# A change to a kernel

A Trainium2 kernel in Tile. Each change is traced through the code before it is run; then its result is given, and at the end why.

## The inputs

From the reference program:

~~~python
D_MODEL = 1024
BATCH = 1
SEQ = 512
DEPTH = 1
HEAD_DIM = 64
N_HEADS_A = 8
N_HEADS_B = 8
N_HEADS = N_HEADS_A + N_HEADS_B
D_A = N_HEADS_A * HEAD_DIM
D_B = N_HEADS_B * HEAD_DIM
D_MIX = D_A + D_B
N_IDX_HEADS = 4
IDX_DIM = 64
TOPK_MAX = 256
DIL_PATTERNS = ((128, 1), (512, 4), (2048, 16))
BLOCK = 128
N_BUCKETS = 32
MAX_DISTANCE = 128
EPS = 1e-6
SPLITS = (D_A, D_A, D_A, D_A, N_IDX_HEADS * IDX_DIM, IDX_DIM, N_IDX_HEADS, D_B, D_B, D_B, D_B)
D_IN = sum(SPLITS)
N_HEADS_2 = 8
N_KV = 2
GROUP = N_HEADS_2 // N_KV
ROT_DIM = HEAD_DIM // 4
ROPE_THETA = 500000.0
CMP_BLOCK = 32
CMP_STRIDE = 16
CMP_HIDDEN = 4 * HEAD_DIM
SEL_BLOCK = 64
SEL_TOPK = 16
WINDOW = 512
Q_BLOCK = 128
N_NSA_BRANCHES = 3
ATTN_WIDTH = N_HEADS_2 * HEAD_DIM
KV_WIDTH = N_KV * HEAD_DIM
POOL_WIDTH = 512
POOL_WINDOWS = (2, 4, 8, 16)
POOL_GROUP = POOL_WIDTH // len(POOL_WINDOWS)
D_FF = 4 * D_MODEL
IN_WIDTH = sum(IN_SIZES)
NEG_INF = -1e30
FORCE_SCORE = 1e4
_drawn_inputs = setup_inputs
def setup_inputs(seed=0):
    out = dict(first_inputs(seed))
    for name, value in second_inputs(seed + 1).items():
        if name != "x":
            out[name + "_2"] = value
    return out
def setup_inputs(seed=0):
    import zlib
    import numpy as np
    out = dict(_drawn_inputs(seed))
    spreads = {}
    factors = {'norm_gain': 5.57,
     'rel_bias': 6.114,
     'q_norm_a': 8.0,
     'k_norm_a': 8.0,
     'q_norm_b': 8.0,
     'k_norm_b': 8.0,
     'cmp_pe_k_2': 64.0,
     'cmp_pe_v_2': 64.0,
     'norm_mix_2': 8.0,
     'cmp_k_w1_2': 8.0,
     'cmp_k_w2_2': 8.0,
     'cmp_v_w1_2': 8.0,
     'cmp_v_w2_2': 8.0,
     'w_branch_attn_2': 8.0,
     'pool_scale_2': 25.301,
     'norm_mlp_2': 37.083}
    for name, (base, spread) in spreads.items():
        noise = np.random.default_rng([zlib.crc32(name.encode()), seed]).standard_normal(out[name].shape)
        drawn = base * np.exp(spread * noise) if base else spread * noise
        out[name] = __import__('jax').numpy.asarray(drawn.astype(out[name].dtype))
    for name, factor in factors.items():
        out[name] = (out[name] * factor).astype(out[name].dtype)
    return out
~~~

## The kernel

This version passes the check below. Parts that the changes do not touch are left out, as marked.

~~~python
# ... lines 1 to 3 stand in the diff
import concourse.bass as bass
import concourse.tile as tile
from concourse import mybir
F32 = mybir.dt.float32
F32R = mybir.dt.float32r
I32 = mybir.dt.int32
AF = mybir.ActivationFunctionType
OP = mybir.AluOpType
AX = mybir.AxisListType
PSUM = bass.MemoryType.PSUM
DRAM = bass.MemoryType.DRAM
S = 512
D = 1024
KD = D // 128
NB = S // 128
EPS = 1e-6
BIG = 1e30
TOPK = 128
# ... lines 22 to 28 stand in the diff
    k, _ = w.shape
    w3 = w.reshape(k // 128, 128, -1)
    parts, offs, off = [], [], 0
    for cols, kk in groups:
        sub = w3[:, :, cols]
        units = []
        for k0 in range(0, k // 128, kk):
            u = np.ascontiguousarray(sub[k0:k0 + kk].transpose(1, 0, 2))
            parts.append(u.reshape(-1))
            units.append((off, k0, kk, len(cols)))
            off += u.size
        offs.append(units)
# ... lines 41 to 43 left out
def _groups_1():
    o = dict(qa=0, ka=512, va=1024, za=1536, qi=2048, ki=2304, wi=2368, qb=2372, kb=2884, vb=3396, zb=3908)
    g = [("idx", _r(o["qi"], 324), 2)]
    for s in "ba":
        for p in range(4):
            g.append((f"qk{s}{p}", _r(o["q" + s] + 128 * p, 128) + _r(o["k" + s] + 128 * p, 128), 4))
        for p in range(2):
            g.append((f"v{s}{p}", _r(o["v" + s] + 256 * p, 256), 4))
            g.append((f"z{s}{p}", _r(o["z" + s] + 256 * p, 256), 4))
# ... lines 53 to 70 left out
def _consts():
    hot = np.zeros((32, NVEC), np.float32)
    add = np.full((16, NVEC), BIG, np.float32)
# ... lines 74 to 94 left out
    strip = np.where(384 + np.arange(128)[:, None] - np.arange(512)[None, :] >= 0, 0.0, BIG).astype(np.float32)
# ... lines 96 to 106 left out
def _program(ctx, tc, nc, ap, units, out):
    consts = ctx.enter_context(tc.tile_pool(name="consts", bufs=1))
    wp = ctx.enter_context(tc.tile_pool(name="wp", bufs=3))
    xp = ctx.enter_context(tc.tile_pool(name="xp", bufs=1))
    ps = ctx.enter_context(tc.tile_pool(name="ps", bufs=1, space=PSUM))
    dp = ctx.enter_context(tc.tile_pool(name="dp", bufs=1, space=DRAM))
    def bank(tag):
        return ps.tile([128, 512], F32, name=tag, tag=tag, bufs={"g": 3, "s": 2, "pt": 2, "av": 1}[tag])
    def mm(o, lhsT, rhs, start, stop):
        nc.tensor.matmul(o, lhsT, rhs, start=start, stop=stop, skip_group_check=True)
    def tr(o, in_, n=128):
        nc.tensor.transpose(o, in_, ident[:n, :n])
    def act(o, i, f=AF.Copy, **kw):
        nc.scalar.activation(o, i, f, **kw)
    def stt(o, a, s, b, op0, op1, eng=None):
        (eng or nc.vector).scalar_tensor_tensor(o, a, s, b, op0=op0, op1=op1)
    def tt(o, a, b, op, eng=None):
        (eng or nc.vector).tensor_tensor(o, a, b, op=op)
    def ts(o, a, s1, s2=None, op0=OP.mult, op1=None, eng=None):
        if op1 is None:
            (eng or nc.vector).tensor_scalar(o, a, s1, None, op0=op0)
        else:
            (eng or nc.vector).tensor_scalar(o, a, s1, s2, op0=op0, op1=op1)
    def split(h, l, src, eng=None):
        act(h, src)
        tt(l, src, view(h), OP.subtract, eng)
    def wload(name, unit, hi="act", lo="pool"):
        off, k0, kk, cols = unit
        n = kk * cols
        raw = wp.tile([128, 1024], F32, name="wr", tag="wr", bufs=2)
        src = ap[name]
        nc.sync.dma_start(raw[:, :n], bass.AP(tensor=src.tensor, offset=src.offset + off, ap=[[n, 128], [1, n]]))
        wh = wp.tile([128, 1024], F32R, name="wh", tag="wh", bufs=3)
        wl = wp.tile([128, 1024], F32R, name="wl", tag="wl", bufs=3)
        if hi == "act":
            act(wh[:, :n], raw[:, :n])
        else:
            nc.vector.tensor_copy(wh[:, :n], raw[:, :n])
        if lo == "pool":
            tt(wl[:, :n], raw[:, :n], view(wh[:, :n]), OP.subtract, nc.gpsimd)
        else:
# ... lines 148 to 182 stand in the diff
            if hook:
                hook(u)
            k0, kk, wh, wl = wload(name, u, **conv)
            for c in range(nch):
                sl = slice(c * 128, (c + 1) * 128)
                for k in range(kk):
                    st = iu == 0 and k == 0
                    en = iu == len(us) - 1 and k == kk - 1
# ... lines 191 to 196 stand in the diff
            evac(c, banks[c])
    def rsqrt(y, m, tmp):
        ts(y.bitcast(I32), m.bitcast(I32), -0.5, 1597463007.0, OP.mult, OP.add)
        for _ in range(3):
# ... lines 201 to 206 stand in the diff
        return t
    def tok_stats(ssum, rs_t, rs_b):
        b = bank("pt")
        for i in range(NB):
            mm(b[:, i:i + 1], ssum[:, i * 128:(i + 1) * 128], ones, True, True)
        m = consts.tile([128, NB], F32, name="st_m", tag="st_m")
        y = rs_t
        tmp = consts.tile([128, NB], F32, name="st_t", tag="st_t")
        ts(m, b[:, :NB], 1.0 / D, EPS, OP.mult, OP.add)
        rsqrt(y, m, tmp)
        if rs_b is not None:
            b2 = bank("pt")
            for i in range(NB):
                tr(b2[:, i * 128:(i + 1) * 128], y[:, i:i + 1].to_broadcast([128, 128]))
            act(rs_b, b2)
    XH = [xp.tile([128, S], F32R, name=f"xh{k}", tag=f"xh{k}") for k in range(KD)]
    XL = [xp.tile([128, S], F32R, name=f"xl{k}", tag=f"xl{k}") for k in range(KD)]
# ... lines 224 to 229 left out
    x1_dram = dp.tile([128, KD, S], F32, name="x1_dram")
    vec_dram = dp.tile([16, NVEC], F32, name="vec_dram")
    p1 = ExitStack()
    sb = p1.enter_context(tc.tile_pool(name="p1", bufs=1))
    def T(shape, dt=F32, tag=None, bufs=1):
        return sb.tile(shape, dt, name=tag, tag=tag, bufs=bufs)
    ssum = T([128, S], tag="th")
    def load_x(k):
        xr = T([128, S], tag="mix", bufs=5)
        nc.sync.dma_start(xr, ap["xT"][:, k, :])
        act(XH[k], xr, scale=ng[:, k:k + 1])
        stt(XL[k], xr, ng[:, k:k + 1], view(XH[k]), OP.mult, OP.subtract)
        if k == 0:
            act(ssum, xr, AF.Square)
        else:
            sq = T([128, S], tag="z", bufs=3)
            act(sq, xr, AF.Square)
            tt(ssum, ssum, sq, OP.add, nc.gpsimd)
    def bias_vectors():
        hot = T([32, NVEC], tag="raw", bufs=2)
        nc.gpsimd.dma_start(hot, ap["hot"])
        vadd = T([16, NVEC], tag="vx", bufs=3)
        nc.gpsimd.dma_start(vadd, ap["add"])
        rbt = T([32, 16], tag="rbt")
        nc.gpsimd.dma_start(rbt, ap["rel_bias"])
        vec = T([16, NVEC], tag="vx", bufs=3)
        for c in range(2):
            b = bank("s")
            mm(b[:16, :320], rbt, hot[:, c * 320:(c + 1) * 320], True, True)
            tt(vec[:, c * 320:(c + 1) * 320], vadd[:, c * 320:(c + 1) * 320], b[:16, :320], OP.subtract)
        nc.gpsimd.dma_start(vec_dram, vec)
# ... lines 261 to 267 stand in the diff
        b = bank("s")
# ... lines 269 to 275 stand in the diff
        nc.vector.tensor_tensor_reduce(out=p[:, :n], in0=b[:, :n], in1=nbm, scale=1.0, scalar=3e38,
                                       op0=OP.add, op1=OP.min, accum_out=mx)
        sm = T([128, 1], tag="sm", bufs=4)
# ... lines 279 to 288 stand in the diff
        src = pt[:, :n].rearrange("p (j q) -> p j q", q=128)
        w = 256 if i == NB - 1 else 0
        lo = i * 128 - w
        dst = lambda t: t[:, lo:lo + n // 128 * PSTEP].rearrange("p (j q) -> p j q", q=PSTEP)[:, :, w:w + 128]
        act(dst(pth), src)
        tt(dst(ptl), src, view(dst(pth)), OP.subtract)
    def prob_tiles(T):
        ts_ = [T([128, PSIZE], F32R, tag=t) for t in ("pth", "ptl")]
        for t in ts_:
            nc.gpsimd.memset(view(t[:, 3 * PSTEP + 256:3 * PSTEP + 384]), 0.0)
        return ts_
    def av(o, vx, pth, ptl, start, stop):
        for j in range(NB):
            c = min(j * 128, 256)
# ... lines 303 to 308 stand in the diff
        act(tmp[a:a + 64], o[c:c + 64])
        tt(dst[a:a + 64], o[a:a + 64], tmp[a:a + 64], OP.add)
    def stack_q(qs, b, scale=None):
        for e, (o, x) in enumerate(((0, 64), (64, 0))):
            g = 1.0 if scale is None else scale if isinstance(scale, float) else scale[o:o + 64]
            act(qs[o:o + 64, e], b[o:o + 64], scale=g)
            stt(qs[x:x + 64, e], b[o:o + 64], g, view(qs[o:o + 64, e]), OP.mult, OP.subtract)
    def stack_k(kh, b, scale=None):
        for e, (o, x) in enumerate(((0, 64), (64, 0))):
            g = 1.0 if scale is None else scale[o:o + 64]
            act(kh[o:o + 64, e], b[o:o + 64], scale=g)
            nc.sync.dma_start(view(kh[x:x + 64, e]), view(kh[o:o + 64, e]))
    QI = [T([128, 2, S], F32R, tag="qs", bufs=3) for _ in range(2)]
    KIH = T([128, 2, S], F32R, tag="kh", bufs=3)
    KIL = T([128, S], F32R, tag="kl", bufs=3)
    wi = consts.tile([128, NB, 4], F32, name="wi")
    idx = T([128, NB, 324], tag="pth")
    def evac_idx(tb, o):
        act(idx[:, tb], o, scale=rs_t[:, tb:tb + 1])
        ts(wi[:, tb, :], idx[:, tb, 320:324], 1.0 / 16)
    gemm_t("w1", units["w1"]["idx"], XH, XL, evac_idx, hook=lambda u: [load_x(k) for k in range(u[1], u[1] + u[2])], tags=("s", "s", "pt", "av"),
           then=lambda: tok_stats(ssum, rs_t, rs_b), hi="dve", lo="dve")
    bias_vectors()
    for hp in range(2):
        b = bank("pt")
        for tb in range(1, NB):
            tr(b[:, tb * 128:(tb + 1) * 128], idx[:, tb, hp * 128:(hp + 1) * 128])
        stack_q(QI[hp][:, :, 128:], b[:, 128:])
    b = bank("av")
    for tb in range(NB):
        tr(b[:64, tb * 128:(tb + 1) * 128], idx[:, tb, 256:320])
    act(KIH[:64, 0], b[:64])
    act(KIH[64:, 0], b[:64])
    tt(KIL[:64], b[:64], view(KIH[:64, 0]), OP.subtract)
    tt(KIL[64:], b[:64], view(KIH[:64, 0]), OP.subtract)
    score = {}
    for i in range(1, NB):
        n = (i + 1) * 128
        score[i] = T([128, n], tag=f"sel{i}")
        for h in range(4):
            b = scores(QI[h // 2][:, h % 2, i * 128:(i + 1) * 128], KIH[:, 0], KIL, i, h % 2)
            r = T([128, S], tag="sb", bufs=3)
            act(r[:, :n], b[:, :n], AF.Relu)
            prev = score[i]
            if h == 0:
                prev = T([128, S], tag="nbm", bufs=2)[:, :n]
                ts(prev, cstrip[:, (3 - i) * 128:(3 - i) * 128 + n], -1.0, eng=nc.gpsimd)
# ... lines 356 to 365 stand in the diff
    ML = [T([128, S], F32R, tag=f"ml{c}") for c in range(8)]
# ... lines 367 to 373 stand in the diff
            sq = T([128, 2, 4, 64], tag="sq")
            tt(sq, raw[:, t:t + 2], raw[:, t:t + 2], OP.mult, nc.gpsimd)
            nc.vector.reduce_sum(m[:, 4 * t:4 * t + 8], sq.rearrange("p b h d -> p (b h) d"), axis=AX.X)
        ts(m, m, 1.0 / 64, EPS, OP.mult, OP.add)
        y = T([128, NB * 4], tag="qy", bufs=2)
# ... lines 379 to 404 stand in the diff
            VX[s, 2 * p2 + e] = vx[e]
        def evac(tb, o):
            o4 = o.rearrange("p (e h d) -> p e h d", e=2, h=2)
            for e in range(2):
# ... lines 409 to 415 stand in the diff
            Z[s, 2 * p2 + c] = z
            stt(z, o, 0.5, rs_b, OP.mult, OP.mult)
# ... lines 418 to 475 stand in the diff
        if c == 0:
            act(ssum, x, AF.Square)
        else:
# ... lines 479 to 495 stand in the diff
    def T(shape, dt=F32, tag=None, bufs=1):
        return sb2.tile(shape, dt, name=tag, tag=tag, bufs=bufs)
    rot_t = cload("rot_t", [128, NB, 32], sb2)
    rot_c = cload("rot_c", [64, 32], sb2)
    cmask = cload("cmask", [128, NB, 32], sb2)
    pe = cload("pe", [128, 2, 16], sb2)
    w2c = cload("w2c", [128, 2, 2, 64], sb2)
    def rope(x, rot, shape, full):
        a = T(full + [16], tag="ra")[:shape[0]]
        c = T(full + [16], tag="rb")[:shape[0]]
        bc = lambda u, v: rot(u, v).to_broadcast(shape + [v - u])
        tt(a, x(0, 16), bc(0, 16), OP.mult)
        tt(c[..., 0:8], x(8, 16), bc(16, 24), OP.mult)
        tt(c[..., 8:16], x(0, 8), bc(24, 32), OP.mult)
        tt(x(0, 16), a, c, OP.add)
    KCH = T([128, 2, 640], F32R, tag="kch")
    KCL = T([128, 2, 640], F32R, tag="kcl")
    nc.gpsimd.memset(view(KCH), 0.0)
    nc.gpsimd.memset(view(KCL), 0.0)
# ... lines 515 to 517 left out
    def evac_cv(s, o):
        z = T([128, 2, S // 2], tag="mix", bufs=4)
        for g in range(2):
            for j in range(2):
                sl = slice(g * 64, g * 64 + 64)
                tt(z[j * 64:j * 64 + 64, g], o[sl, j::2], rs_b[sl, j::2], OP.mult)
        zp = T([128, 16, 2, 32], tag="raw")
# ... lines 525 to 532 stand in the diff
            ms = slice(8 * half, 8 * half + 8)
            src = z[:, :, 8 * half:8 * half + 248].rearrange("p g (n m) -> p m g n", m=8)
            tt(zp[:, ms, :, :31], src, pe[:, s, ms, None, None].to_broadcast([128, 8, 2, 31]), OP.add)
        split(zh, zl, zp)
        ZP[s] = (zh, zl)
    def compress():
        for s in range(2):
            yield from compress_one(s, *ZP[s])
        while True:
            yield
    def compress_one(s, zh, zl):
        b = bank(("av", "s")[s])
        for u in units["cw1"][str(s)]:
            k0, kk, wh, wl = wload("cw1", u, lo="dve")
            for k in range(kk):
                h = zh[:, k0 + k].rearrange("p g n -> p (g n)")
                l = zl[:, k0 + k].rearrange("p g n -> p (g n)")
                mm(b[:64, :256], h, wh[:, k], k0 + k == 0, False)
                mm(b[:64, :256], h, wl[:, k], False, False)
                mm(b[:64, :256], l, wh[:, k], False, k0 + k == 15)
            yield
# ... lines 554 to 556 left out
        q = T([128, 256], tag="nl")[:64]
# ... lines 558 to 560 left out
        act(q, q, AF.Tanh, scale=math.sqrt(2.0 / math.pi))
# ... lines 562 to 568 left out
        if s == 0:
            for c in range(2):
                mm(b[:64, :64], ht[:, c].rearrange("p g n -> p (g n)"), w2c[:, 0, c], c == 0, c == 1)
            kc = T([128, 64], tag="kc")[:64]
            act(kc, b[:64, :64], scale=0.5)
            rope(lambda u, v: kc[:, u:v], lambda u, v: rot_c[:, u:v], [64], [128])
            b = bank("pt")
            tr(b[:64, :64], kc, 64)
            src = b[:64, :64].rearrange("p (g n) -> p g n", g=2)[:, :, None, :].to_broadcast([64, 2, 4, 32])
            dst = lambda t, o: t[o:o + 64].rearrange("p g (r c) -> p g r c", c=160)[..., 0:32]
            for o in (0, 64):
                act(dst(KCH, o), src)
            for o in (0, 64):
                tt(dst(KCL, o), src, view(dst(KCH, 0)), OP.subtract)
        else:
            rep = T([128, 2, 2, 4, 32], tag="sb", bufs=3)
            nc.vector.tensor_copy(rep, ht[:, :, :, None, :].to_broadcast([128, 2, 2, 4, 32]))
            for g in range(2):
                for c in range(2):
                    mm(b[:, g * 64:(g + 1) * 64], rep[:, c, g].rearrange("p r n -> p (r n)"), w2c[:, 1, c],
                       c == 0, c == 1)
            src = b[:, :128].rearrange("p (g d) -> p g d", g=2)
            act(VC[:, :, 0], src, scale=0.5)
            stt(VC[:, :, 1], src, 0.5, view(VC[:, :, 0]), OP.mult, OP.subtract)
    gemm_e("w2", units["w2"]["cv"], XH, XL, evac_cv, then=lambda: tok_stats(ssum, rs_t, rs_b))
    KH = T([128, 4, S], F32R, tag="kh")
    KL = T([128, 4, S], F32R, tag="kl")
    VX = T([128, NB, 4, 2, 64], F32R, tag="vx")
# ... lines 597 to 613 stand in the diff
            nc.sync.dma_start(view(KL[x:x + 64, 2 * p + e]), view(KL[o:o + 64, 2 * p + e]))
    def evac_v(tb, o):
        r = rs_t[:, tb:tb + 1]
        v = o[:, :256].rearrange("p (h d) -> p h d", h=4)
        act(VX[:, tb, :, 0, :], v, scale=r)
        stt(VX[:, tb, :, 1, :], v, r, view(VX[:, tb, :, 0, :]), OP.mult, OP.subtract)
        ts(gates[:, tb], o[:, 256:280], r)
    gemm_t("w2", units["w2"]["vv"], XH, XL, evac_v, hook=more, tags=("g", "g", "g", "s"))
# ... lines 622 to 641 stand in the diff
        nl = T([128, NB, 4, 32], tag="nl")
        f16 = lambda t: t.rearrange("p i r n -> p (i r) n")
        tt(nl, b.rearrange("p (i r n) -> p i r n", i=NB, r=4),
           cmask[:, :, None, :].to_broadcast([128, NB, 4, 32]), OP.add)
        mn = T([128, 16], tag="cmn")
        nc.vector.tensor_reduce(out=mn, in_=f16(nl), axis=AX.X, op=OP.min)
        ts(mn, mn, 1e29, None, OP.min)
        tt(f16(nl), f16(nl), mn[:, :, None].to_broadcast([128, 16, 32]), OP.subtract)
        act(nl, nl, AF.Exp, scale=-1.0)
        sm = T([128, 16], tag="csm")
        nc.vector.reduce_sum(sm, f16(nl), axis=AX.X)
        ts(sm, sm, 1e-30, None, OP.max)
        nc.vector.reciprocal(sm, sm)
# ... lines 655 to 692 stand in the diff
            u = T([128, S + 16], tag="th", bufs=3)
            nc.gpsimd.memset(u[:, :16], 0.0)
            tt(u[:, 16:], o, rs_b, OP.mult)
            cur = u
            for k in range(g + 1):
                sh = 1 << k
                nx = T([128, S + 16], tag="th", bufs=3)
                nc.gpsimd.memset(nx[:, :16], 0.0)
                tt(nx[:, 16:], cur[:, 16:], cur[:, 16 - sh:16 - sh + S], OP.add, nc.gpsimd)
                cur = nx
            t16 = T([128, 16], tag="t16")
# ... lines 704 to 710 stand in the diff
            _, _, wh, wl = PW
            mm(b, wh[:, g], uh, True, False)
            mm(b, wh[:, g], ul, False, False)
            mm(b, wl[:, g], uh, False, True)
            act(PMH[g], b, scale=pscale[:, g:g + 1])
            stt(PML[g], b, pscale[:, g:g + 1], view(PMH[g]), OP.mult, OP.subtract)
        return evac
    pw_raw = T([128, 4, 128], tag="nl")
    nc.sync.dma_start(pw_raw, ap["pw"])
    pwh = T([128, 4, 128], F32R, tag="pw_h")
# ... lines 721 to 752 stand in the diff
            tt(GB[c], GB[c], th[c], OP.add, nc.gpsimd)
        gemm_e("wba", units["wba"][str(p)], AH, AL, evac)
    for c in range(8):
        act(XH[c], GB[c], scale=0.5)
        stt(XL[c], GB[c], 0.5, view(XH[c]), OP.mult, OP.subtract)
    p2.close()
    p3 = ExitStack()
    sb3 = p3.enter_context(tc.tile_pool(name="p3", bufs=1))
    def T(shape, dt=F32, tag=None, bufs=1):
        return sb3.tile(shape, dt, name=tag, tag=tag, bufs=bufs)
# ... lines 763 to 767 left out
    ssum = T([128, S], tag="ssum")
    for g, us in units["wo2"].items():
        def evac(c, o, g=int(g)):
            c = 2 * g + c
            nc.sync.dma_start(res[c], x1_dram[:, c, :])
            tt(res[c], o, res[c], OP.add)
            next_x(T, c, res[c], ssum, ng3, YH, YL, "xsq", 2)
        gemm_e("wo2", us, XH, XL, evac)
    HH = [T([128, S], F32R, tag=f"hh{c}") for c in range(16)]
    HL = [T([128, S], F32R, tag=f"hl{c}") for c in range(16)]
    ssum2 = T([128, S], tag="ssum2")
    for half in range(2):
        for p in range(8):
            def evac(c, o, p=p):
                c = 2 * p + c
                r = T([128, S], tag="r", bufs=3)
                stt(r, o, 0.0, rs_b, OP.max, OP.mult)
                act(r, r, AF.Square)
                split(HH[c], HL[c], r)
            then = (lambda s=ssum: tok_stats(s, rs_t, rs_b)) if half == p == 0 else None
            gemm_e("wf1", units["wf1"][str(8 * half + p)], YH, YL, evac, then=then, lo="dve")
        for p in range(4):
            us = units["wf2"][str(p)][4 * half:4 * half + 4]
            us = [(o, k0 - 16 * half, kk, cols) for o, k0, kk, cols in us]
            def evac(c, o, p=p):
                c = 2 * p + c
                tt(res[c], o, res[c], OP.add)
                if half:
                    if c == 0:
                        act(ssum2, res[c], AF.Square)
                    else:
                        sq = T([128, S], tag="xsq", bufs=2)
                        act(sq, res[c], AF.Square)
                        tt(ssum2, ssum2, sq, OP.add)
# ... lines 802 to 807 left out
def _arrays(inputs):
    f = {k: np.asarray(v) for k, v in inputs.items()}
    a, units = {}, {}
# ... lines 811 to 813 left out
        units[name] = {g[0]: o for g, o in zip(groups, offs)}
# ... lines 815 to 840 left out
def kernel(**inputs):
    import concourse.bacc as bacc
    from concourse.bass_utils import run_bass_kernel_spmd
    arrays, units = _arrays(inputs)
# ... lines 845 to 855 left out
~~~

## The check

Each version is built for the chip and then run in the instruction-level simulator with its race detector on. The run must end, and the outputs must be finite and agree with the reference within bounds. A version can fail by a data race, a semaphore race, a deadlock, NaN or inf, wrong values, a read of memory that it has not written, or a refusal by the build. The simulator fills memory that was never written with NaN and refuses most reads of bytes that still belong to an earlier tile. Tile gives a tile its slot at its first write; tiles of one tag take their slots in the order in which the code first writes them, while other ready work may be reordered; a deadlock over slots is found when the kernel is built. The race detector takes semaphore waits and drains, with what follows from them, as order. Queue order serves between TensorE's matmuls and transposes, except in the row-tile case below; on another engine it does not order a compute instruction's write after an earlier compute instruction's read, whatever the distance. It also counts as data races, when nothing orders them, two engines on one PSUM bank and 32-partition quadrant, reads included; two matmuls from different row tiles of one tiling mode into one bank and quadrant; and two Pool instructions in which different Q7 cores both read or both write the same 16 partitions, the cores being counted from each operand's start partition. A wait on an engine's compute instruction covers its earlier compute instructions. Most reads of SBUF or PSUM bytes last written under another tensor's name are refused, padding included.

## Change 1, to the kernel above

~~~diff
--- before.py
+++ after.py
@@ -1,3 +1,4 @@
+import itertools
 import math
 from contextlib import ExitStack
 import numpy as np
@@ -22,7 +23,7 @@
 PSTEP = 384
 PSIZE = 3 * PSTEP + S
 NVEC = 640
-A_HEADS, B_HEADS = 8, 8
+AHEAD = 2
 def view(t):
     return t.bitcast(F32)
 def _pack(w, groups):
@@ -148,35 +149,41 @@
             tt(wl[:, :n], raw[:, :n], view(wh[:, :n]), OP.subtract)
         r = lambda t: t[:, :n].rearrange("p (k c) -> p k c", k=kk)
         return k0, kk, r(wh), r(wl)
-    def gemm_t(name, us, XH, XL, evac, tbs=range(NB), tags=("g",) * 4, hook=None, then=None, **conv):
+    def run(steps):
+        for _ in steps:
+            pass
+    def gemm_t(*args, **kw):
+        run(steps_t(*args, **kw))
+    def gemm_e(*args, **kw):
+        run(steps_e(*args, **kw))
+    def steps_t(name, us, XH, XL, evac, tbs=range(NB), tags=("g",) * 4, hook=None, then=None, **conv):
         n = us[0][3]
         per = 512 // n if n <= 256 else 1
-        banks = {}
         tbs = list(tbs)
-        for q in range(0, len(tbs), per):
-            b = bank(tags[q // per])
-            for r in range(per):
-                if q + r < len(tbs):
-                    banks[tbs[q + r]] = (b[:, r * n:(r + 1) * n], r == 0)
+        groups = [tbs[q:q + per] for q in range(0, len(tbs), per)]
+        banks = [bank(tags[q]) for q in range(len(groups))]
+        at = lambda q, r: banks[q][:, r * n:(r + 1) * n]
         for iu, u in enumerate(us):
             if hook:
                 hook(u)
             k0, kk, wh, wl = wload(name, u, **conv)
-            for k in range(kk):
-                for t in tbs:
-                    o, first = banks[t]
-                    st = iu == 0 and k == 0 and first
-                    en = iu == len(us) - 1 and k == kk - 1
-                    xh = XH[k0 + k][:, t * 128:(t + 1) * 128]
-                    xl = XL[k0 + k][:, t * 128:(t + 1) * 128]
-                    mm(o, xh, wh[:, k, :], st, False)
-                    mm(o, xh, wl[:, k, :], False, False)
-                    mm(o, xl, wh[:, k, :], False, en)
+            for q, group in enumerate(groups):
+                for k in range(kk):
+                    for r, t in enumerate(group):
+                        st = iu == 0 and k == 0 and r == 0
+                        en = iu == len(us) - 1 and k == kk - 1
+                        xh = XH[k0 + k][:, t * 128:(t + 1) * 128]
+                        xl = XL[k0 + k][:, t * 128:(t + 1) * 128]
+                        mm(at(q, r), xh, wh[:, k, :], st, False)
+                        mm(at(q, r), xh, wl[:, k, :], False, False)
+                        mm(at(q, r), xl, wh[:, k, :], False, en)
+                    yield 3 * n * len(group)
         if then:
             then()
-        for t in tbs:
-            evac(t, banks[t][0])
-    def gemm_e(name, us, XH, XL, evac, hook=None, then=None, **conv):
+        for q, group in enumerate(groups):
+            for r, t in enumerate(group):
+                evac(t, at(q, r))
+    def steps_e(name, us, XH, XL, evac, hook=None, then=None, **conv):
         nch = us[0][3] // 128
         banks = [bank("g") for _ in range(nch)]
         for iu, u in enumerate(us):
@@ -191,6 +198,7 @@
                     mm(banks[c], wh[:, k, sl], XH[k0 + k], st, False)
                     mm(banks[c], wh[:, k, sl], XL[k0 + k], False, False)
                     mm(banks[c], wl[:, k, sl], XH[k0 + k], False, en)
+                    yield 3 * S
         if then:
             then()
         for c in range(nch):
@@ -201,6 +209,18 @@
             stt(tmp, y, -0.5, y, OP.mult, OP.mult)
             tt(tmp, tmp, m, OP.mult)
             stt(y, tmp, 1.5, y, OP.add, OP.mult)
+    def weave(main, slots, fills, total):
+        chain = itertools.chain(*fills)
+        done = 0
+        with tc.manual_schedule(engines={mybir.EngineType.PE}):
+            for i in range(slots):
+                next(main)
+                while done < total * (i + 1) / slots:
+                    c = next(chain, None)
+                    if c is None:
+                        break
+                    done += c
+            run(chain)
     def cload(name, shape, pool=None):
         t = (pool or consts).tile(shape, F32, name=name, tag=name)
         nc.gpsimd.dma_start(t, ap[name])
@@ -261,7 +281,7 @@
     cstrip = cload("strip", [128, S])
     gcol = cload("gcol", [128, 4])
     gq = consts.tile([128, 2], F32, name="gq")
-    ts(gq, gcol[:, 0:4:2], -0.125)
+    stt(gq, gcol[:, 0:4:2], -0.125, gcol[:, 1:4:2], OP.mult, OP.mult)
     def scores(q, kh, kl, i, half):
         n = max((i + 1) * 128, 256)
         o = slice(half * 64, half * 64 + 64)
@@ -269,7 +289,7 @@
         mm(b[:, :n], q, kh[:, :n], True, False)
         mm(b[:, :n], q[o], kl[o, :n], False, True)
         return b
-    def softmax_t(T, b, i, nbm, pth, ptl, gate=None):
+    def softmax(T, b, i, nbm, gate=None, on_act=False):
         n = (i + 1) * 128
         p = T([128, S], tag="sb", bufs=3)
         mx = T([128, 1], tag="mx", bufs=4)
@@ -279,10 +299,15 @@
         act(p[:, :n], p[:, :n], AF.Exp, bias=mx, scale=-1.0, accum_out=sm)
         ri = T([128, 1], tag="ri", bufs=4)
         nc.vector.reciprocal(ri, sm)
-        if gate is None:
+        if on_act:
+            act(p[:, :n], p[:, :n], scale=ri)
+        elif gate is None:
             ts(p[:, :n], p[:, :n], ri)
         else:
             ts(p[:, :n], p[:, :n], ri, gate, OP.mult, OP.mult)
+        return p
+    def turn(p, i, pth, ptl):
+        n = (i + 1) * 128
         pt = bank("pt")
         for j in range(i + 1):
             tr(pt[:, j * 128:(j + 1) * 128], p[:, j * 128:(j + 1) * 128])
@@ -303,6 +328,28 @@
             sl = slice(j * PSTEP + c, j * PSTEP + S)
             mm(o[:, c:], vx(j), pth[:, sl], start and j == 0, False)
             mm(o[:, c:], vx(j), ptl[:, sl], False, stop and j == NB - 1)
+    def attend(T, jobs, pth, ptl):
+        turns, vals = [], []
+        def advance():
+            if vals:
+                vals.pop(0)()
+            if turns:
+                p, i, values = turns.pop(0)
+                turn(p, i, pth, ptl)
+                if i == NB - 1:
+                    vals.append(values)
+        for hook, sc, nbm, gate, values, light in jobs:
+            for i in range(NB):
+                hook(i)
+                m = nbm(i)
+                turns.append((softmax(T, sc(i), i, m, gate(i), light), i, values))
+                yield
+                if len(turns) > AHEAD:
+                    advance()
+                yield
+        while turns or vals:
+            advance()
+            yield
     def merge(T, o, dst, half):
         tmp = T([128, S], tag="tmp")
         a, c = (0, 64) if half == 0 else (64, 0)
@@ -356,10 +403,11 @@
             stt(score[i], r[:, :n], wi[:, i, h:h + 1], prev, OP.mult, OP.add)
     def select(i):
         w = score[i]
-        m8 = T([128, 8], tag=f"m8_{i}")
+        m8 = T([128, 8], tag="m8")
         for _ in range(TOPK // 8):
             nc.vector.max(out=m8, in_=w)
             nc.vector.match_replace(out=w, in_to_replace=m8, in_values=w, imm_value=-3e38)
+            yield
         ts(w, w, -2e38, BIG, OP.is_gt, OP.mult)
     PTH, PTL = prob_tiles(T)
     MH = [T([128, S], F32R, tag=f"mh{c}") for c in range(8)]
@@ -367,7 +415,7 @@
     QK, VX, Z, RAW = {}, {}, {}, {}
     def qk_pair(s, p):
         raw = T([128, NB, 4, 64], tag="raw", bufs=2)
-        gemm_t("w1", units["w1"][f"qk{s}{p}"], XH, XL,
+        yield from steps_t("w1", units["w1"][f"qk{s}{p}"], XH, XL,
                lambda tb, o: act(raw[:, tb].rearrange("p h d -> p (h d)"), o, scale=rs_t[:, tb:tb + 1]))
         m = T([128, NB * 4], tag="qm", bufs=2)
         for t in range(0, NB, 2):
@@ -379,26 +427,28 @@
         tmp = T([128, NB * 4], tag="qt", bufs=2)
         rsqrt(y, m, tmp)
         f = raw.rearrange("p b h d -> p (b h) d")
-        tt(f, f, y[:, :, None].to_broadcast([128, NB * 4, 64]), OP.mult)
+        tt(f, f, y[:, :, None].to_broadcast([128, NB * 4, 64]), OP.mult, nc.gpsimd)
         RAW[s, p] = raw
-    def qk_stack(s, p):
-        raw = RAW.pop((s, p))
+    def stack_pair_q(s, p):
+        raw = RAW[s, p]
         qs = T([128, 2, S], F32R, tag="qs", bufs=3)
         kh = T([128, 2, S], F32R, tag="kh", bufs=3)
         kl = T([128, S], F32R, tag="kl", bufs=3)
         QK[s, p] = (qs, kh, kl)
-        gi = 0 if s == "a" else 1
         b = bank("pt")
         for tb in range(NB):
             tr(b[:, tb * 128:(tb + 1) * 128], raw[:, tb, 0:2].rearrange("p h d -> p (h d)"))
+        gi = 0 if s == "a" else 1
         stack_q(qs, b, gq[:, gi:gi + 1])
+    def stack_pair_k(s, p):
+        raw = RAW.pop((s, p))
+        _, kh, kl = QK[s, p]
         b = bank("pt")
         for tb in range(NB):
             tr(b[:, tb * 128:(tb + 1) * 128], raw[:, tb, 2:4].rearrange("p h d -> p (h d)"))
-        k = gcol[:, 2 * gi + 1:2 * gi + 2]
-        stack_k(kh, b, k)
+        stack_k(kh, b)
         for e, o in enumerate((0, 64)):
-            stt(kl[o:o + 64], b[o:o + 64], k[o:o + 64], view(kh[o:o + 64, e]), OP.mult, OP.subtract)
+            tt(kl[o:o + 64], b[o:o + 64], view(kh[o:o + 64, e]), OP.subtract)
     def v_pairs(s, p2):
         vx = [T([128, NB, 2, 2, 64], F32R, tag="vx", bufs=3) for _ in range(2)]
         for e in range(2):
@@ -409,7 +459,7 @@
                 act(vx[e][:, tb, :, 0, :], o4[:, e], scale=rs_t[:, tb:tb + 1])
                 stt(vx[e][:, tb, :, 1, :], o4[:, e], rs_t[:, tb:tb + 1], view(vx[e][:, tb, :, 0, :]),
                     OP.mult, OP.subtract)
-        gemm_t("w1", units["w1"][f"v{s}{p2}"], XH, XL, evac)
+        yield from steps_t("w1", units["w1"][f"v{s}{p2}"], XH, XL, evac)
     def z_pairs(s, p2):
         def evac(c, o):
             z = T([128, S], tag="z", bufs=3)
@@ -418,58 +468,63 @@
             th = T([128, S], tag="th")
             act(th, z, AF.Tanh)
             stt(z, th, 1.0, z, OP.add, OP.mult)
-        gemm_e("w1", units["w1"][f"z{s}{p2}"], XH, XL, evac)
+        yield from steps_e("w1", units["w1"][f"z{s}{p2}"], XH, XL, evac)
     MIX = {}
-    def attn_pair(s, p):
-        qk_stack(s, p)
-        qs, kh, kl = QK.pop((s, p))
-        vx = VX.pop((s, p))
-        mix = MIX[s, p] = T([128, S], tag="mix", bufs=5)
-        for hl in range(2):
-            h = (0 if s == "a" else 8) + 2 * p + hl
-            st = T([128, S], tag="strip", bufs=2)
-            v = vec_dram
-            nc.sync.dma_start(st, bass.AP(tensor=v.tensor, offset=v.offset + h * NVEC, ap=[[1, 128], [1, S]]))
-            for i in range(NB):
-                n = (i + 1) * 128
-                nbm = st[:, :n][:, ::-1]
-                if s == "a" and i:
-                    w = T([128, S], tag="nbm", bufs=2)
-                    tt(w[:, :n], nbm, score[i], OP.add, nc.gpsimd)
-                    nbm = w[:, :n]
-                b = scores(qs[:, hl, i * 128:(i + 1) * 128], kh[:, hl], kl, i, hl)
-                softmax_t(T, b, i, nbm, PTH, PTL)
+    def pair_job(n, hl, hooks):
+        s, p = order[n]
+        v = vec_dram
+        h = (0 if s == "a" else 8) + 2 * p + hl
+        st = T([128, S], tag="strip", bufs=2)
+        def hook(i):
+            if i == 0:
+                nc.sync.dma_start(st, bass.AP(tensor=v.tensor, offset=v.offset + h * NVEC, ap=[[1, 128], [1, S]]))
+            hooks.get((hl, i), lambda: None)()
+        def sc(i):
+            qs, kh, kl = QK[s, p]
+            return scores(qs[:, hl, i * 128:(i + 1) * 128], kh[:, hl], kl, i, hl)
+        def nbm(i):
+            n = (i + 1) * 128
+            m = st[:, :n][:, ::-1]
+            if s == "a" and i:
+                w = T([128, S], tag="nbm", bufs=2)
+                tt(w[:, :n], m, score[i], OP.add, nc.gpsimd)
+                m = w[:, :n]
+            return m
+        def values():
+            vx = VX[s, p]
+            if hl == 0:
+                MIX[s, p] = T([128, S], tag="mix", bufs=5)
             o = bank("av")
             av(o, lambda j: vx[:, j, hl].rearrange("p a d -> p (a d)"), PTH, PTL, True, True)
-            merge(T, o, mix, hl)
+            merge(T, o, MIX[s, p], hl)
+        return hook, sc, nbm, lambda i: None, values, n < 4
     def finish_pair(s, p):
         c = p if s == "a" else 4 + p
         m = MIX.pop((s, p))
         tt(m, m, Z.pop((s, p)), OP.mult, nc.gpsimd)
         split(MH[c], ML[c], m)
     order = [(s, p) for s in "ba" for p in range(4)]
-    def prep(n):
-        if n < 8:
-            s, p = order[n]
-            qk_pair(s, p)
-            if p % 2 == 0:
-                v_pairs(s, p // 2)
-    prep(0)
-    prep(1)
-    for n, (s, p) in enumerate(order):
-        attn_pair(s, p)
-        if n < 3:
-            select(n + 1)
-        prep(n + 2)
-        if s == "b":
-            if p % 2 == 0:
-                z_pairs(s, p // 2)
-            finish_pair(s, p)
-    for p in range(4):
-        if p % 2 == 0:
-            z_pairs("a", p // 2)
-        finish_pair("a", p)
+    picks = itertools.chain(*(select(i) for i in (3, 2, 1)))
+    def first_jobs():
+        for n, (s, p) in enumerate(order):
+            hooks = {}
+            if n < 7:
+                hooks[1, 0] = lambda n=n: stack_pair_q(*order[n + 1])
+                hooks[1, 2] = lambda n=n: stack_pair_k(*order[n + 1])
+            if 1 <= n <= 4:
+                hooks[1, 1] = lambda n=n: finish_pair(*order[n - 1])
+            if n == 7:
+                hooks[1, 1] = lambda: finish_pair("a", 0)
+                hooks[1, 3] = lambda: finish_pair("a", 1)
+            for hl in range(2):
+                yield pair_job(n, hl, hooks)
+    run(qk_pair("b", 0))
+    run(v_pairs("b", 0))
+    stack_pair_q("b", 0)
+    stack_pair_k("b", 0)
+    run(qk_pair("b", 1))
     ng2 = cload("ng2", [128, KD])
+    ssum = xp.tile([128, S], F32, name="ssum", tag="ssum")
     def next_x(TT, c, x, ssum, gain, XH, XL, tag, bufs):
         act(XH[c], x, scale=gain[:, c:c + 1])
         stt(XL[c], x, gain[:, c:c + 1], view(XH[c]), OP.mult, OP.subtract)
@@ -479,17 +534,33 @@
             sq = TT([128, S], tag=tag, bufs=bufs)
             act(sq, x, AF.Square)
             tt(ssum, ssum, sq, OP.add)
-    ssum = xp.tile([128, S], F32, name="ssum", tag="ssum")
-    for g, us in units["wo1"].items():
-        us = us[::-1]
-        def evac(c, o, g=int(g)):
+    def out_proj(g, half):
+        def evac(c, o):
             c = 2 * g + c
             xr = T([128, S], tag="mix", bufs=5)
-            nc.sync.dma_start(xr, ap["xT"][:, c, :])
+            nc.sync.dma_start(xr, (x1_dram if half else ap["xT"])[:, c, :])
             tt(xr, o, xr, OP.add)
             nc.sync.dma_start(x1_dram[:, c, :], xr)
-            next_x(T, c, xr, ssum, ng2, XH, XL, "z", 3)
-        gemm_e("wo1", us, MH, ML, evac)
+            if half:
+                next_x(T, c, xr, ssum, ng2, XH, XL, "z", 3)
+        yield from steps_e("wo1", [units["wo1"][str(g)][1 - half]], MH, ML, evac)
+    main = attend(T, first_jobs(), PTH, PTL)
+    def with_picks(main):
+        for _ in main:
+            next(picks, None)
+            yield
+    main = with_picks(main)
+    task = 8 * 12 * 256
+    weave(main, 64, [z_pairs("b", 0), qk_pair("b", 2), v_pairs("b", 1), qk_pair("b", 3), qk_pair("a", 0),
+                     z_pairs("b", 1), v_pairs("a", 0), qk_pair("a", 1)], 8 * task)
+    run(picks)
+    weave(main, 64, [qk_pair("a", 2), v_pairs("a", 1), qk_pair("a", 3), z_pairs("a", 0), z_pairs("a", 1)]
+          + [out_proj(g, 0) for g in range(4)], 7 * task)
+    run(main)
+    finish_pair("a", 2)
+    finish_pair("a", 3)
+    for g in range(4):
+        run(out_proj(g, 1))
     p1.close()
     p2 = ExitStack()
     sb2 = p2.enter_context(tc.tile_pool(name="p2", bufs=1))
@@ -525,8 +596,7 @@
         if s == 0:
             zh, zl = (T([128, 16, 2, 32], F32R, tag=t) for t in ("pth", "ptl"))
         else:
-            zz = T([128, 2, 16, 2, 32], F32R, tag="qs")
-            zh, zl = zz[:, 0], zz[:, 1]
+            zh, zl = (T([128, 16, 2, 32], F32R, tag="qs", bufs=3) for _ in range(2))
         nc.gpsimd.memset(zp[:, :, :, 31:], 0.0)
         zv = z.rearrange("p g (n m) -> p m g n", m=8)
         for half in range(2):
@@ -597,17 +667,20 @@
     gates = T([128, NB, 24], tag="gates")
     def raw_t(name, hook=None):
         raw = T([128, NB, 4, 64], tag="raw")
-        gemm_t("w2", units["w2"][name], XH, XL,
+        yield from steps_t("w2", units["w2"][name], XH, XL,
                lambda tb, o: act(raw[:, tb].rearrange("p h d -> p (h d)"), o, scale=rs_t[:, tb:tb + 1]), hook=hook)
         rope(lambda u, v: raw[..., u:v], lambda u, v: rot_t[:, :, None, u:v], [128, NB, 4], [128, NB, 4])
-        for p in range(2):
-            b = bank("pt")
-            for tb in range(NB):
-                tr(b[:, tb * 128:(tb + 1) * 128], raw[:, tb, 2 * p:2 * p + 2].rearrange("p h d -> p (h d)"))
-            yield p, b
+        RAW[name] = raw
+    def pair_t(name, p):
+        b = bank("pt")
+        for tb in range(NB):
+            tr(b[:, tb * 128:(tb + 1) * 128], RAW[name][:, tb, 2 * p:2 * p + 2].rearrange("p h d -> p (h d)"))
+        return b
     comp = compress()
     more = lambda u=None: next(comp)
-    for p, b in raw_t("kk", more):
+    run(raw_t("kk", more))
+    for p in range(2):
+        b = pair_t("kk", p)
         stack_k(KH[:, 2 * p:2 * p + 2], b)
         for e, (o, x) in enumerate(((0, 64), (64, 0))):
             tt(KL[o:o + 64, 2 * p + e], b[o:o + 64], view(KH[o:o + 64, 2 * p + e]), OP.subtract)
@@ -622,20 +695,20 @@
     act(gates, gates, AF.Tanh, scale=0.5)
     ts(gates, gates, 0.5, 0.5, OP.mult, OP.add)
     PTH, PTL = prob_tiles(T)
-    MIX = []
-    def nsa_group(g):
-        qs = T([128, 4, S], F32R, tag="qs")
-        for p, b in raw_t(f"q{g}", None if g else more):
-            stack_q(qs[:, 2 * p:2 * p + 2], b, -0.125)
-        if g == 0:
-            more()
+    MIX, QS, PC = {}, {}, {}
+    def stack_group(g, p):
+        QS[g, p] = T([128, 2, S], F32R, tag="qs", bufs=3)
+        stack_q(QS[g, p], pair_t(f"q{g}", p), -0.125)
+    def compressed(g):
         b = bank("s")
         for r in range(4):
+            q = QS[g, r // 2][:, r % 2]
             kc = slice(r * 128, (r + 1) * 128)
-            mm(b, KCH[:, g, kc], qs[:, r], r == 0, False)
-            mm(b, KCL[:, g, kc], qs[:, r], False, r == 3)
-        sc = T([128, S], tag="sb", bufs=3)
+            mm(b, KCH[:, g, kc], q, r == 0, False)
+            mm(b, KCL[:, g, kc], q, False, r == 3)
+        sc = T([128, S], tag="pch")
         act(sc, b)
+        yield
         b = bank("pt")
         for i in range(NB):
             tr(b[:, i * 128:(i + 1) * 128], sc[:, i * 128:(i + 1) * 128])
@@ -655,38 +728,45 @@
         s4 = sm.rearrange("p (i r) -> p i r", r=4)
         tt(s4, s4, gates[:, :, 4 * g:4 * g + 4], OP.mult)
         tt(f16(nl), f16(nl), sm[:, :, None].to_broadcast([128, 16, 32]), OP.mult)
+        yield
         b = bank("pt")
         for i in range(NB):
             tr(b[:, i * 128:(i + 1) * 128], nl[:, i].rearrange("p r n -> p (r n)"))
         pch = T([128, S], F32R, tag="pch")
         pcl = T([128, S], F32R, tag="pcl")
         split(pch, pcl, b)
-        for p in range(2):
-            mix = T([128, S], tag="mix", bufs=4)
-            MIX.append(mix)
-            for e in range(2):
-                r = 2 * p + e
-                o = bank("av")
+        PC[g] = (pch, pcl)
+    out_bank = {}
+    def branch_job(n, hooks):
+        g, r, br = n // 8, n // 2 % 4, n % 2
+        p, e, kv = r // 2, r % 2, 2 * br + g
+        def sc(i):
+            return scores(QS[g, p][:, e, i * 128:(i + 1) * 128], KH[:, kv], KL[:, kv], i, e)
+        def nbm(i):
+            return cstrip[:, (3 - i) * 128:(3 - i) * 128 + (i + 1) * 128]
+        def gate(i):
+            c = 8 + 8 * br + 4 * g + r
+            return gates[:, i, c:c + 1]
+        def values():
+            if br == 0:
+                o = out_bank["o"] = bank("av")
                 rr = slice(32 * r, 32 * r + 32)
                 vc = VC[rr, g].rearrange("p a d -> p (a d)")
+                pch, pcl = PC[g]
                 mm(o, vc, pch[rr], True, False)
                 mm(o, vc, pcl[rr], False, False)
-                for br in range(2):
-                    kv = 2 * br + g
-                    for i in range(NB):
-                        n = (i + 1) * 128
-                        b = scores(qs[:, r, i * 128:(i + 1) * 128], KH[:, kv], KL[:, kv], i, e)
-                        gc = 8 + 8 * br + 4 * g + r
-                        softmax_t(T, b, i, cstrip[:, (3 - i) * 128:(3 - i) * 128 + n], PTH, PTL,
-                                  gates[:, i, gc:gc + 1])
-                    av(o, lambda j: VX[:, j, kv].rearrange("p a d -> p (a d)"), PTH, PTL, False, br == 1)
-                merge(T, o, mix, e)
+            o = out_bank["o"]
+            av(o, lambda j: VX[:, j, kv].rearrange("p a d -> p (a d)"), PTH, PTL, False, br == 1)
+            if br == 1:
+                if e == 0:
+                    MIX[2 * g + p] = T([128, S], tag="mix", bufs=4)
+                merge(T, o, MIX[2 * g + p], e)
+        return (lambda i: hooks.get((n, i), lambda: None)()), sc, nbm, gate, values, False
     icnt = cload("icnt", [128, 4, 16], sb2)
     pscale = cload("pscale", [128, 4], sb2)
     PMH = [T([128, S], F32R, tag=f"mh{c}") for c in range(4)]
     PML = [T([128, S], F32R, tag=f"ml{c}") for c in range(4)]
     GB = [T([128, S], tag=f"gb{c}") for c in range(8)]
-    nsa_group(0)
     def evac_u(p):
         def evac(c, o):
             g = 2 * p + c
@@ -704,7 +784,7 @@
             tt(t16, cur[:, 16:32], icnt[:, g], OP.mult)
             stt(cur[:, 16:], cur[:, 16:], 1.0 / (1 << (g + 1)), u[:, 16:], OP.mult, OP.subtract)
             tt(cur[:, 16:32], t16, u[:, 16:32], OP.subtract)
-            uh = T([128, S], F32R, tag="uh")
+            uh = T([128, S], F32R, tag="nl")
             ul = T([128, S], F32R, tag="ul")
             split(uh, ul, cur[:, 16:])
             b = bank("s")
@@ -721,32 +801,45 @@
     pwl = T([128, 4, 128], F32R, tag="pw_l")
     split(pwh, pwl, pw_raw, nc.gpsimd)
     PW = (0, 4, pwh, pwl)
-    for p in range(2):
-        gemm_e("w2", units["w2"][f"u{p}"], XH, XL, evac_u(p))
+    def pool_in(p):
+        yield from steps_e("w2", units["w2"][f"u{p}"], XH, XL, evac_u(p))
     def gate_th(name, p, store):
         def evac(c, o):
             th = T([128, S], tag="th", bufs=3)
             tt(th, o, rs_b, OP.mult)
             act(th, th, AF.Tanh, scale=0.5)
             store[2 * p + c] = th
-        gemm_e("w2", units["w2"][f"{name}{p}"], XH, XL, evac)
+        yield from steps_e("w2", units["w2"][f"{name}{p}"], XH, XL, evac)
     def branch_pool(p):
         th = {}
-        gate_th("gb", p, th)
+        yield from gate_th("gb", p, th)
         def evac(c, o):
             c = 2 * p + c
             stt(GB[c], th[c], 1.0, o, OP.add, OP.mult)
-        gemm_e("wbp", units["wbp"][str(p)], PMH, PML, evac)
-    nsa_group(1)
-    for p in range(4):
-        branch_pool(p)
+        yield from steps_e("wbp", units["wbp"][str(p)], PMH, PML, evac)
+    run(raw_t("q0", more))
+    more()
+    stack_group(0, 0)
+    stack_group(0, 1)
+    cmp = [compressed(0), compressed(1)]
+    hooks = {(0, 0): lambda: next(cmp[0]), (0, 2): lambda: next(cmp[0]), (1, 0): lambda: next(cmp[0], None),
+             (6, 0): lambda: stack_group(1, 0), (6, 2): lambda: stack_group(1, 1),
+             (8, 0): lambda: next(cmp[1]), (8, 2): lambda: next(cmp[1]), (9, 0): lambda: next(cmp[1], None)}
+    th0 = {}
+    main = attend(T, (branch_job(n, hooks) for n in range(16)), PTH, PTL)
+    weave(main, 128, [pool_in(0), raw_t("q1"), pool_in(1)] + [branch_pool(p) for p in range(4)]
+          + [gate_th("ga", 0, th0)], 10 * task)
+    run(main)
     AH = [T([128, S], F32R, tag=f"mh{c}") for c in range(4)]
     AL = [T([128, S], F32R, tag=f"ml{c}") for c in range(4)]
     for c in range(4):
         split(AH[c], AL[c], MIX[c])
     for p in range(4):
         th = {}
-        gate_th("ga", p, th)
+        if p:
+            run(gate_th("ga", p, th))
+        else:
+            th = th0
         def evac(c, o, p=p, th=th):
             c = 2 * p + c
             stt(th[c], th[c], 1.0, o, OP.add, OP.mult)
~~~

### Trace

**Step 1. Hunks in order.**
- `itertools` import; `AHEAD = 2` replaces the head constants.
- `gemm_t` becomes generator `steps_t`: loop order unit, group, k, block; banks from `tags`.
- `steps_e` yields `3 * S` per k.
- `weave`: interleaves generators under `tc.manual_schedule(engines={PE})`.
- `gq` now includes `gcol[:, 1:4:2]`.
- `softmax_t` splits into `softmax` (`sb`, bank `s`) and `turn` (bank `pt`, PTH/PTL).
- `attend`: queues `turns`, `vals`.
- `select`: generator, one tag `m8`.
- `qk_pair`: multiply moves to gpsimd; `qk_stack` splits; k gain dropped.
- `v_pairs`, `z_pairs`: generators.
- `pair_job`, `first_jobs`: hooks; tags `strip`, `nbm`, `mix`, `qs`, `kh`, `kl`.
- `out_proj`: two halves through `x1_dram`; two weaves.
- Phase 2: `qs` bufs=3; `raw_t`/`pair_t`; `compressed` with `sc` on tag `pch`; `branch_job`; `uh` on tag `nl`; third weave; `th0`.

**Step 2. `steps_t` accumulation.** With n=256, per=2: bank q holds two blocks, and `st` is true only at `iu == 0 and k == 0 and r == 0`. The Trainium skill, PSUM — Partial Sum Buffer, allows this: one first flag per bank and quadrant, disjoint columns. Interleaved attention uses `s`, `pt`, `av`, so nothing clears a `g` bank mid-group.

**Step 3. Gains.** The score is Σ_d q_d·gq_d·k_d·gk_d; both gains are per partition d. Putting gk on q gives the same product. `kl` is now `b − kh`, matching an unscaled `kh`. The gpsimd multiply has only SBUF operands (`f`, `y`), all from partition 0.

**Step 4. `attend` timing.** Softmax t = 8n+4hl+i occupies slots 2t and 2t+1. At step t≥2, `advance` runs a pending `values`, then turns t−2. Turn of i=3 (t=4j+3) happens at step 4j+5, `values` at 4j+6, just before the turn of 4j+4 overwrites PTH. So `av` reads all four turns first.
Does `sb` bufs=3 suffice? Softmax t takes the slot of t−3, turned at step t−1. It fits exactly. After the last job, the `while` loop drains: turn 62, turn 63, values.

**Step 5. Weave 1 arithmetic.** task = 24576. `qk_pair` and `v_pairs`: 2 units × 2 groups × 4 k = 16 yields of 1536. `z_pairs`: 16 yields of 1536. Eight fills, 64 slots: 2 yields per slot, 8 slots per fill. Fill f (from 0) runs slots 8f..8f+7; its evacuation runs in slot 8f+8, after `next(main)`; the last one in `run(chain)`.
- RAW b2 ready slot 16; used at n=1 hook (1,0), t=12, slot 24.
- VX b2/b3 ready slot 24; first `values` of n=2 at t=22, slot 45.
- RAW b3 ready 32, used slot 40. RAW a0 ready 40, used 56. RAW a1 at end, used 72.
- Z b0/b1 ready 8; `finish_pair` at t=13, 21. Z b2/b3 ready 48; finishes at t=29 (slot 58), 37.
- `finish_pair(n−1)` at t=8n+5 follows the last merge at t=8n+2.
No key is missing.

**Step 6. Slot counts, phase 1.**
- `raw` (2): a0, written slot 40, takes b2's slot, freed by `stack_pair_k` at slot 28; b3 at 32 takes b1's (slot 12); a1 at 64 takes b3's (slot 44).
- `z` (3): b2 takes the free slot; b3 at slot 48 needs b0's, finished at slot 26.
- `vx` (3): b2 free; b3 at slot 24 needs b0's, last read at t=10, slot 21. a0, a1 at slot 56 need b1 (slot 37) and b2 (t=26, slot 53). Closed narrowly.
- `qs`, `kh`, `kl` (3): QI, KIH, KIL are released before attention; two pairs are live.
- `strip` (2): allocated when the job is pulled, previous one read four steps earlier.

**Step 7. `picks`.** 3 × 16 = 48 yields; call 17 finishes select(3) with its `ts`, call 49 finishes select(1). 64 calls occur before the first "a" `nbm` reads `score[i]` at t=33. `m8` tiles are used one after another.

**Step 8. Weave 2.** Costs: five tasks plus 4 × `out_proj` (one unit, kk=4, 2 chunks: 8 × 1536 = half a task) = 7 tasks, 112 yields, 1.75 per slot. Fill f's evacuation runs on yield 16(f+1)+1, local slot j with 1.75(j+1) > 16(f+1): j=9, 18, 27, 36, 45.
- RAW a2 ready j=9; used n=5, t=44, j=24. Its slot (a0) freed at slot 60.
- VX a2/a3 at j=18 (global 82): needs b3's slot (t=34, slot 69) and a0's (last values t=42, slot 85). The second tile's write is issued at slot 82, before that read?
VX tiles in order: b0, b1, b2, b3, a0, a1, a2, a3. Live at slot 82: a0, a1; b3 is gone. a2 takes b3's slot; a3 must wait for a0, whose last `av` is issued in slot 85 (local j=21).

**Step 9. Does that wait close a cycle?** The a3 writes (ACT, DVE) wait for the `av` at j=21. PE order is manual. PE work before it: `qk_pair("a",3)` matmuls at j=18..20. That fill calls `bank("g")` twice. `v_pairs` holds two of three `g` banks, each unreleased until the a3 writes read `o4[:, 1]`. Group 0 gets the free bank: yields 33..36, issued at j=18 (done reaches 34), j=19 (35), j=20 (ceil 36.75 = 37). Yield 37 is group 1, k=0, issued in slot j=20, after `next(main)`. Slot j=20 is global 84, the softmax of t=42; the `advance` with `values` is in global 85. So group 1's first matmul stands ahead of the `av` in PE order.
The cycle: that matmul needs a `g` bank; both others wait for the a3 evacuation; the a3 tile needs a `vx` slot; a0's slot is released only by the `av` queued behind the matmul. a1 is read later still.

**Step 10. Recheck of the count.** Yields 1..16 are qk a2, 17..32 v a1, 33.. qk a3. After slot j, done = ceil(1.75(j+1)): j=17 gives 32, j=18 gives 34, j=19 gives 35, j=20 gives 37. Main: 64 calls consumed in weave 1, so j=20 is call index 84, step 42's first yield. n=4, hl=1: t=36..39; turn 39 at step 41; values at step 42's `advance`, call 85. The order holds. The same test in weave 1: b3 at slot 24 follows slot 21, so no cycle there. Whether `manual_schedule` fixes PE to issue order is not shown by the printed code. The name and use indicate it does. The `vx` line shows bufs=3; the earlier `vadd`/`vec` tiles add no slots.

**Step 11. Remaining places.** `out_proj` half 0 uses unit index 1, k0=4..7, the "b" chunks, finished by t=37. `mix` (5): at j≥45, a0..a2 live, a3 at t=62, `xr` cycling in the rest. Z a2/a3 at j=45: a3's z needs a0's slot, finished at t=61 (j=58) on gpsimd, while later `out_proj` matmuls need `g` banks: a second candidate cycle, since PE scores before t=61 sit behind them only if that hook depends on them; it depends on `mix` a0 and z alone, so possible rather than certain. Phase 2: `sc` and `pch` of group 1 share one slot with PC[0], last read near job 6; `uh` on `nl` interleaves with `compressed`; `th0` holds two of three `th` slots after the last `branch_pool`. The group packing lines are left out, but `qk` and `v` units are printed.

**Step 12. Weighing.** The `vx`/`g` cycle of steps 9–10 is fixed by issue order and would be found at build, ahead of any race or value fault. It rests on PE keeping issue order inside `weave`. The forecast is a deadlock.

Verdict before the run: it deadlocks (chance of passing: 17 in 100).

### Result

The version deadlocked.

~~~text
DeadlockException: Deadlock detected!
Tile vx_2912 (needed by I-3139, InstActivation from kernel.py::121) is waiting for a slot of tag 'vx' (without tag= or offset=, a tile's tag is its name) of pool 'p1' (bufs=3); all of that tag's slots are held by vx_2217, vx_2218, vx_2911.
Tile wh_3500 (needed by I-3502, InstActivation from kernel.py::121) is waiting for a slot of tag 'wh' (without tag= or offset=, a tile's tag is its name) of pool 'wp' (bufs=3); all of that tag's slots are held by wh_3158, wh_3261, wh_3398.
Tile strip_3637 (needed by I-3638, InstDMACopy from kernel.py::480) is waiting for a slot of tag 'strip' (without tag= or offset=, a tile's tag is its name) of pool 'p1' (bufs=2); all of that tag's slots are held by strip_3282, strip_3485.
Tile g_3155 (needed by I-3206, InstMatmult from kernel.py::117) is waiting for a slot of tag 'g' (without tag= or offset=, a tile's tag is its name) of pool 'ps' (bufs=3); all of that tag's slots are held by g_2913, g_2914, g_3154.
Tile wr_3674 (needed by I-3675, InstDMACopy from kernel.py::139) is waiting for a slot of tag 'wr' (without tag= or offset=, a tile's tag is its name) of pool 'wp' (bufs=2); all of that tag's slots are held by wr_3498, wr_3579.
Tile nbm_3416 (needed by I-3417, InstTensorTensor from kernel.py::125) is waiting for a slot of tag 'nbm' (without tag= or offset=, a tile's tag is its name) of pool 'p1' (bufs=2); all of that tag's slots are held by nbm_3240, nbm_3337.
If the tiles on a line above must be live at the same time, raise bufs= for their tag or give some of them another tag.
  line 944, in kernel: with tile.TileContext(nc) as tc:
~~~

## Trying a fix

Steps 8 to 10 found this fault: vx_2912 is the second "a" 2/3 value tile, vx_2217 holds the slot it needs, and g_3155 is group 1 of qk_pair("a", 3), behind g_2913, g_2914 and g_3154. Running v_pairs("a", 1) after both qk_pair fills breaks the cycle.

~~~diff
--- before.py
+++ after.py
@@ -555,5 +555,5 @@
                      z_pairs("b", 1), v_pairs("a", 0), qk_pair("a", 1)], 8 * task)
     run(picks)
-    weave(main, 64, [qk_pair("a", 2), v_pairs("a", 1), qk_pair("a", 3), z_pairs("a", 0), z_pairs("a", 1)]
+    weave(main, 64, [qk_pair("a", 2), qk_pair("a", 3), v_pairs("a", 1), z_pairs("a", 0), z_pairs("a", 1)]
           + [out_proj(g, 0) for g in range(4)], 7 * task)
     run(main)
~~~

The value fill now evacuates in slot 91, after the av of slot 85 that frees a0's slot, and before the first values of a2 in slot 109. The last raw tile is written in slot 82, after its slot's reader in 76, and is used in 104. No memory is added. The remaining risk is a fault hidden so far, in the z and mix tiles or the third weave; their counts appear to close. Chance of passing: 77 in 100.

The patched version passed the check.

The run confirms that the one-line reorder cures the cycle and bares no second fault; the patched version was not run on a chip. The whole weave stays, and no order beyond the PE order that `weave` fixes is added. It gives up some lead: a2's values arrive in slot 91 instead of 82, for use in 109.

## Why change 1 failed

The rule that decides is the check's own: a tile waits for its slot until the earlier tile's last use, and a wait that leads back to itself is a deadlock found at build. Here `tc.manual_schedule(engines={mybir.EngineType.PE})` lets no ready matmul pass a blocked one. In the kernel before the change, `prep(n + 2)` issued these values after the whole of `attn_pair` of a0, with no manual schedule.

On a chip. The build stops while the instructions are being ordered, so no program exists and nothing reaches a chip.

The trace in hindsight. The forecast was right. Steps 8 to 10 decided it, and their counts hold: yield 37 after call 84, `values` at call 85. The cycle closes only if PE keeps issue order, which the deadlock bears out and so answers the doubt in step 10.

Step 6 is false on `strip`: "read four steps earlier". With `bufs=2` the reused slot belongs to the job two back, last read five steps earlier.

Steps 8 and 11 guessed kk=4 for `wo1`, whose grouping is left out. The `z` cycle that step 11 suspected is no deadlock: the patched version keeps that order of `z_pairs` and `finish_pair` and passed. Those finishes run off PE on tiles that are already complete, so a later place in the code does not hold them behind the `out_proj` matmuls.

To carry over. When generators are interleaved under a fixed PE order, find for each new tile the call that writes it and the call that frees its tag's slot. If the write comes first, check whether the freeing use runs on PE, or needs a PE result, behind a PE instruction that itself waits on the blocked write. That wait may be for a PSUM bank that the blocked evacuation still holds, as here, or for an operand that the blocked write makes.
